# A change to a kernel

A Trainium2 kernel in raw Bass. Each change is traced through the code before it is run; then its result is given, and at the end why.

## The inputs

From the reference program:

~~~python
D_MODEL = 1024
BATCH = 1
SEQ = 2048
DEPTH = 1
DEC_BATCH = 1
DEC_SEQ = 64
PAST_LEN = 512
CHUNK = 64
D_MIX = D_MODEL
D_SSD = D_MIX // 2
P_SSD = 64
H_SSD = D_SSD // P_SSD
G_SSD = 2
HG_SSD = H_SSD // G_SSD
N_STATE = 64
CONV_W = 4
D_CONV = D_SSD + 2 * G_SSD * N_STATE
D_ATT = D_MIX - D_SSD
HD_ATT = 64
H_ATT = D_ATT // HD_ATT
Q_BLOCK = 128
D_IN = D_SSD + D_CONV + H_SSD + 3 * D_ATT + H_ATT
N_EGROUPS = 4
EXPERTS_PER_GROUP = 4
N_EXPERTS = N_EGROUPS * EXPERTS_PER_GROUP
TOP_K = 2
D_EXPERT = D_MODEL // 2
MOE_BLOCK = 256
EPS = 1e-6
NEG_BIG = -1e30
kernel_name = 'hymba_ssd_fox_hmoe_stream_step'
~~~

The reference program's inputs, by name, type and shape:

~~~text
x_prompt: float32 [1, 2048, 1024]
x_sample: float32 [1, 64, 1024]
c_prompt: float32 [1, 1024]
c_sample: float32 [1, 1024]
cache_k: float32 [1, 1, 512, 8, 64]
cache_v: float32 [1, 1, 512, 8, 64]
cache_logf: float32 [1, 1, 512, 8]
state_conv: float32 [1, 1, 3, 768]
state_ssm: float32 [1, 1, 8, 64, 64]
norm1_w: float32 [1, 1024]
w_ada: float32 [1, 1024, 6144]
b_ada: float32 [1, 6144]
w_in: float32 [1, 1024, 2832]
conv_w: float32 [1, 4, 768]
conv_b: float32 [1, 768]
dt_bias: float32 [1, 8]
a_log: float32 [1, 8]
d_skip: float32 [1, 8]
ssd_norm_w: float32 [1, 512]
f_bias: float32 [1, 8]
attn_norm_w: float32 [1, 512]
w_out: float32 [1, 1024, 1024]
norm2_w: float32 [1, 1024]
w_rg: float32 [1, 1024, 4]
b_rg: float32 [1, 4]
w_re: float32 [1, 4, 1024, 4]
b_re: float32 [1, 4, 4]
w_gate: float32 [1, 16, 1024, 512]
w_up: float32 [1, 16, 1024, 512]
w_down: float32 [1, 16, 512, 1024]
final_norm_w: float32 [1024]
w_ada_f: float32 [1024, 2048]
b_ada_f: float32 [2048]
~~~

## The kernel

This version passes the check below. Parts that the changes do not touch are left out, as marked.

~~~python
from contextlib import ExitStack
import concourse.bass as bass
from concourse import mybir
F32 = mybir.dt.float32
F32R = mybir.dt.float32r
I32 = mybir.dt.int32
U32 = mybir.dt.uint32
ACT = mybir.ActivationFunctionType
ALU = mybir.AluOpType
AX = mybir.AxisListType
P = 128
D = 1024
KD = D // P
# ... lines 14 to 17 left out
NT = NT_P + 1
# ... lines 19 to 21 left out
H = 8
HD = 64
NST = 64
# ... lines 25 to 35 left out
NG = 4
# ... lines 37 to 39 left out
R = NE + NG
# ... lines 41 to 50 left out
    def sem(name):
        handles.append(nc.alloc_semaphore(prefix + name))
        return handles[-1]
# ... lines 54 to 81 left out
        last = pe.matmul(out[q, :], c.c_pad[:, k, :], w[:, k - k0, :], start=k < 4, stop=k >= 4)
# ... lines 83 to 85 left out
        last = pe.matmul(out[:, 2 * j:2 * j + 2], both[:, j * P:(j + 1) * P], c.sel[:], start=True, stop=True)
# ... lines 87 to 91 left out
def modulation(nc, c, a, chunks, w_hi, w_lo):
    CH = MOD_CH
    NFIRST = 4
    with ExitStack() as ctx:
        sb = lambda n, s, d=F32: ctx.enter_context(nc.sbuf_tensor(n, s, d))
# ... lines 97 to 100 left out
        both = sb("both", [P, CH])
        sem = stage_semaphores(nc, ctx, "m_")
# ... lines 103 to 126 left out
        def _(act):
# ... lines 128 to 138 left out
            act.activation(c.neg_a[:], c.params[:, 2 * H:3 * H], ACT.Exp).then_inc(negA, 1)
# ... lines 140 to 143 left out
        def _(pe):
            pe.wait_ge(c_silu, 1)
            pe.transpose(ps[2][:, 0:16], srow[:], c.ident[0:16, 0:16])
            pe.transpose(ps[2][:, 128:128 + V_ALL], vrow[:], c.ident[0:V_ALL, 0:V_ALL]).then_inc(small_T, 1)
# ... lines 148 to 175 left out
def load_split_weights(ctx, nc, sem, tag, chunks, w_hi, w_lo, width):
# ... lines 177 to 188 left out
    def round_hi(act):
        for k in range(KD):
            act.wait_ge(loaded[k % RING], 16 * n_dma * (k // RING + 1))
            act.activation(w_hi[:, k, :], stage[:, k % RING, :], ACT.Copy).then_inc(rounded, 1)
    def take_lo(dve):
        for k in range(KD):
            dve.wait_ge(rounded, k + 1)
            dve.tensor_tensor(w_lo[:, k, :], stage[:, k % RING, :], w_hi[:, k, :].bitcast(F32), ALU.subtract).then_inc(split, 1)
# ... lines 197 to 202 left out
def ssd_weights(nc, ctx, a):
    rows = lambda k, lo, hi: a["w_in"][0][k * P:(k + 1) * P, lo:hi]
    chunks = [[(0, H, rows(k, CA, CA + H)), (H, DTF, rows(k, C_F, C_F + H)), (DTF, WA, rows(k, 0, CA))] for k in range(KD)]
    return chunks, [ctx.enter_context(nc.sbuf_tensor(n, [P, KD, WA], F32R)) for n in ("wa_hi", "wa_lo")]
def ssd_branch(nc, c, a, weights, qkv_weights):
    GW = WA // 3
    with ExitStack() as ctx:
        sb = lambda n, s, d=F32: ctx.enter_context(nc.sbuf_tensor(n, s, d))
        sem = stage_semaphores(nc, ctx, "a_")
        w_hi, w_lo = weights
# ... lines 213 to 215 left out
        h_hi, h_lo = sb("ah_hi", [P, KD, P], F32R), sb("ah_lo", [P, KD, P], F32R)
        zx = sb("zx", [P, WA])
        xraw = sb("xraw", [P, NC, CW - 1 + P])
        conv, xbc = sb("conv", [P, NC, P]), sb("xbc", [P, NC, P])
# ... lines 220 to 226 stand in the diff
        seg, mm = sb("seg", [P, H, P]), sb("mm", [P, H, P])
        y, yskip = sb("y", [P, DS]), sb("yskip", [P, DS])
        state, cdl = sb("state", [P, DS]), sb("cdl", [P, 4])
        ssm_rows, ssm0 = sb("ssm_rows", [P, 2, P]), sb("ssm0", [P, 2, P])
        pb = lambda n, w: ctx.enter_context(nc.psum_tensor(n, [P, w], F32))
        p_h, p_zx, p_xs, p_s, p_y = pb("p_h", 1024), pb("p_zx", 1536), pb("p_xs", 512), pb("p_s", 512), pb("p_y", 512)
        p_hv = p_h[:].rearrange("p (k t) -> p k t", t=P)
        p_acum, p_cb, p_lft = p_s[:, 0:2 * H], (p_s[:, 16:16 + P], p_y[:, P:2 * P]), p_s[0:H, 272:400]
        (x_loaded, ssq_ready, ms_ready, ln_ready, rs_ready, xn_ready, xT_done, h32_act, h32_dve, hhi_ready, hlo_ready,
         h_stored, proj_done, zx_ready, xbc_T, xraw_ready, zs_ready, conv_step, conv_ready, carried, xbc_ready, dt_step,
         dt_exp, dt_ln, dt_ready, lf_stored) = map(sem, (
# ... lines 238 to 252 stand in the diff
        def _(sp):
            sp.dma_start(x[:], a["x_prompt"][0, 0:P, :]).then_inc(x_loaded, 16)
            sp.sem_inc(y_stored, 16)
# ... lines 256 to 259 left out
            def load_x(i):
                sp.wait_ge(xn_ready, i)
                if isinstance(i, int) and i == LAST:
# ... lines 263 to 266 left out
            def step(i, nxt=True, front=True, back=True):
                if front:
                    sp.wait_ge(hlo_ready, i * 2 + 2)
                    flat = lambda t: t[:].rearrange("p k t -> p (k t)").bitcast(F32)
                    sp.dma_start(c.h_hi[bass.ds(i, 1)].rearrange("o p d -> (o p) d"), flat(h_hi)).then_inc(h_stored, 16)
                    sp.dma_start(c.h_lo[bass.ds(i, 1)].rearrange("o p d -> (o p) d"), flat(h_lo)).then_inc(h_stored, 16)
# ... lines 273 to 277 left out
                if front:
                    sp.wait_ge(dt_ready, i + 1)
                    if isinstance(i, int) and i == LAST:
# ... lines 281 to 290 left out
            for k in range(EARLY):
                qkv_weights.load(sp, k, wb_loaded)
# ... lines 293 to 298 left out
            sp.dma_start(a["conv_prompt"][0, 0], zx[P - CW + 1:P, DTF + DS:]).then_inc(conv_out, 16)
            sp.wait_ge(carried, LAST)
            with nc.allow_non_contiguous_dma(reason="three rows"):
# ... lines 302 to 307 stand in the diff
            step(NT, nxt=False, front=False)
            ssm_store(2, a["ssm_sample"])
            sp.wait_ge(conv_out, 32)
            sp.wait_ge(ssm_stored, 128)
            sp.wait_ge(y_stored, 16 * (NT + 1))
# ... lines 313 to 324 stand in the diff
            def project(i, g, back):
                if back:
                    pe.wait_ge(zx_ready, i * 3 - 2 + g)
                for k in range(KD):
# ... lines 329 to 331 left out
                    last = product3(pe, p_zx[:, g * 512:g * 512 + GW], h_hi[:, k, :], h_lo[:, k, :], w_hi[:, k, cols], w_lo[:, k, cols],
                                    k == 0, k == KD - 1)
                last.then_inc(proj_done, 1)
            def step(i, nxt=True, front=True, back=True):
                if front:
                    project(i, 0, back)
# ... lines 338 to 354 stand in the diff
                    last.then_inc(xs_T, 1)
                    pe.wait_ge(lft_ready, i)
                    pe.wait_ge(ein_step, i)
                    pe.transpose(p_y[:, 0:P], xbc[:, 4, :], c.ident[:])
                    pe.matmul(p_cb[1], xbc[NST:, 4, :], xbc[NST:, 5, :], start=True, stop=True)
                    pe.matmul(p_cb[0], xbc[0:NST, 4, :], xbc[0:NST, 5, :], start=True, stop=True).then_inc(btok_T, 1)
# ... lines 361 to 364 left out
                if back:
                    pe.wait_ge(m_ready, i)
                    pe.wait_ge(xdt_ready, i)
                    pe.wait_ge(xs_ready, i)
                    for hh in range(H):
                        cols = slice(hh * HD, (hh + 1) * HD)
                        last = pe.matmul(p_xs[:, cols], mm[:, hh, :], xdt[:, cols], start=True, stop=True)
                    last.then_inc(yd_done, 1)
                    pe.wait_ge(btok_ready, i)
                    pe.matmul(p_y[:], xbc[:, 5, :], state[:], start=True, stop=True).then_inc(yo_done, 1)
                    pe.wait_ge(xw_ready, i)
                    pe.wait_ge(lft_ready, i)
                    pe.matmul(p_s[:], b_tok[:], xw[:], start=True, stop=True).then_inc(sm_done, 1)
                if front:
                    pe.wait_ge(zx_ready, i * 3 + 3)
                    if nxt:
# ... lines 381 to 387 stand in the diff
            def ssm_out(tiles):
                pe.wait_ge(st_ready, tiles + 1)
                pe.wait_ge(y_ready, tiles + 1)
                for g in range(2):
                    for j in range(2):
                        at = (2 * g + j) * P
                        last = pe.transpose(p_y[:, at:at + P], state[:, at:at + P], c.ident[:])
# ... lines 395 to 403 left out
            for j in range(2):
                last = pe.transpose(p_xs[:, j * P:(j + 1) * P], ssm0[:, j, :], c.ident[:])
# ... lines 406 to 411 left out
        def _(act):
# ... lines 413 to 415 left out
            def scale(i):
# ... lines 417 to 419 left out
                act.activation(st[:, 3:4], st[:, 2:3], ACT.Exp, scale=-0.5).then_inc(rs_ready, 1)
            def modulate(i, group, first=False):
                act.wait_ge(xT_done, i + 2)
                for k in range(KD // 2):
                    last = act.activation(h32[:, k, :], p_hv[:, k, :], ACT.Identity, bias=c.mod_t[:, group, M_SH1 + k:M_SH1 + k + 1],
                                          scale=c.mod_t[:, group, M_SC1 + k:M_SC1 + k + 1])
                last.then_inc(h32_act, 1)
                if not first:
                    act.wait_ge(proj_done, i * 3 + 3)
                    act.wait_ge(h_stored, i * 32 + 32)
                act.wait_ge(h32_act, i + 2)
                act.activation(h_hi[:, 0:4, :], h32[:, 0:4, :], ACT.Copy).then_inc(hhi_ready, 1)
                act.wait_ge(h32_dve, i + 2)
                act.activation(h_hi[:, 4:8, :], h32[:, 4:8, :], ACT.Copy).then_inc(hhi_ready, 1)
            def step(i, nxt=True, front=True, back=True, group=0):
                if nxt:
                    square(i)
                if back:
# ... lines 438 to 441 left out
                    if not (isinstance(i, int) and i == 1):
                        act.wait_ge(yo_done, i - 1)
                    act.activation(xbc[:], conv[:], ACT.Silu).then_inc(xbc_ready, 1)
                    load_functions(nc, act, LN_EXP)
# ... lines 446 to 459 stand in the diff
                        if back and g == 0:
                            act.wait_ge(xbc_T, i)
                            act.wait_ge(dt_step, i * 9)
                            if isinstance(i, int) and i == LAST:
                                act.wait_ge(conv_out, 16)
                        act.activation(zx[:, g * GW:(g + 1) * GW], p_zx[:, g * 512:g * 512 + GW], ACT.Copy).then_inc(zx_ready, 1)
                        if g == 0:
                            act.wait_ge(dt_step, i * 9 + 3)
                            act.activation(t16[:, 3, :], t16[:, 2, :], ACT.Exp, scale=-1.0).then_inc(dt_exp, 1)
# ... lines 469 to 473 left out
                if front:
# ... lines 475 to 478 left out
                    act.activation(xraw[:, :, CW - 1:], p_hv[:, 0:NC, :], ACT.Copy).then_inc(xraw_ready, 1)
                    for q in range(NC):
                        last = act.activation(conv[:, q, :], p_hv[:, q, :], ACT.Identity, bias=c.vcol[:, V_CB + q:V_CB + q + 1],
                                              scale=c.vcol[:, V_CW + NC * (CW - 1) + q:V_CW + NC * (CW - 1) + q + 1])
                    last.then_inc(conv_first, 1)
# ... lines 484 to 504 left out
        def _(pool):
            heads = lambda t: t.rearrange("p (h d) -> p h d", d=HD)
            wide = lambda t: t.unsqueeze(2).to_broadcast([P, H, HD])
            def step(i):
                pool.wait_ge(xs_ready, i)
# ... lines 510 to 512 left out
                pool.wait_ge(e_ready, i)
                pool.wait_ge(st_ready, i)
                pool.tensor_tensor(heads(xw[:]), heads(xdt[:]), wide(e_out[:, 2 * H:]), ALU.mult).then_inc(xw_ready, 1)
# ... lines 516 to 518 left out
        def _(dve):
# ... lines 520 to 527 left out
            def modulate(i, group, first=False):
# ... lines 529 to 535 left out
                for half in range(2):
                    ks = slice(4 * half, 4 * half + 4)
                    dve.wait_ge(hhi_ready, i * 2 + 3 + half)
                    dve.tensor_tensor(h_lo[:, ks, :], h32[:, ks, :], h_hi[:, ks, :].bitcast(F32), ALU.subtract).then_inc(hlo_ready, 1)
            def step(i, nxt=True, front=True, back=True, group=0):
                if nxt and not back:
                    mean_square(i)
                if back:
                    dve.wait_ge(conv_first, i)
                    if isinstance(i, int) and i == NT:
# ... lines 546 to 557 left out
                    dve.tensor_copy(xraw[:, :, 0:CW - 1], xraw[:, :, P:P + CW - 1]).then_inc(carried, 1)
                    dve.wait_ge(s_done, i)
                    dve.tensor_copy(e_in[:, 0:2 * H], p_acum).then_inc(ein_step, 1)
# ... lines 561 to 571 stand in the diff
                    heads = lambda t: t.rearrange("p (h d) -> p h d", d=HD)
                    wide = lambda t: t.unsqueeze(2).to_broadcast([P, H, HD])
                    dve.wait_ge(xs_ready, i)
                    dve.tensor_tensor(heads(xdt[:]), heads(xs[:]), wide(dt[:]), ALU.mult).then_inc(xdt_ready, 1)
                    dve.wait_ge(btok_T, i)
                    dve.wait_ge(decay_ready, i)
                    for g in range(2):
                        last = dve.tensor_tensor(mm[:, 4 * g:4 * g + 4, :], seg[:, 4 * g:4 * g + 4, :],
                                                 p_cb[g].unsqueeze(1).to_broadcast([P, 4, P]), ALU.mult)
                    last.then_inc(m_ready, 1)
                if front:
                    dve.wait_ge(zx_ready, i * 3 + 1)
# ... lines 584 to 595 left out
                    small(lambda: dve.scalar_tensor_tensor(out=t(6), in0=t(4), scalar=-1.0, in1=t(3), op0=ALU.add, op1=ALU.subtract))
# ... lines 597 to 599 left out
                    small(lambda: dve.tensor_tensor(t(9), t(5), t(8), ALU.subtract))
# ... lines 601 to 604 left out
                    rows = slice(0, P)
                    if isinstance(i, int) and i == LAST:
                        dve.memset(dt[DEC:P, :], 0.0)
# ... lines 608 to 614 stand in the diff
                    for part, (src, done) in enumerate(((p_y, yo_done), (p_xs, yd_done))):
                        dve.wait_ge(done, i)
                        if part == 0:
                            dve.wait_ge(y_stored, i * 16)
                            dve.tensor_tensor(heads(y[:]), heads(src[:]), wide(e_out[:, 0:H]), ALU.mult).then_inc(y_step, 1)
# ... lines 620 to 627 left out
                    for g in range(2):
                        rows = slice(g * NST, (g + 1) * NST)
                        last = dve.tensor_copy(cdl[rows, :], e_out[rows, H + 4 * g:H + 4 * g + 4])
                    last.then_inc(st_step, 1)
                    dve.wait_ge(st_step, i * 2 - 1)
                    for g in range(2):
                        rows = slice(g * NST, (g + 1) * NST)
                        sv = state[rows, g * 256:(g + 1) * 256].rearrange("p (h d) -> p h d", d=HD)
                        last = dve.tensor_tensor(sv, sv, cdl[rows, :].unsqueeze(2).to_broadcast([NST, 4, HD]), ALU.mult)
# ... lines 637 to 639 left out
                    for g in range(2):
                        rows = slice(g * NST, (g + 1) * NST)
                        sv = state[rows, g * 256:(g + 1) * 256]
                        last = dve.tensor_tensor(sv, sv, p_s[rows, g * 256:(g + 1) * 256], ALU.add)
# ... lines 644 to 649 stand in the diff
            normalize(-1, first=True)
            modulate(-1, 0, first=True)
            step(0, back=False)
# ... lines 653 to 661 left out
            for g in range(2):
                rows = slice(g * NST, (g + 1) * NST)
                last = dve.tensor_copy(state[rows, g * 256:(g + 1) * 256], p_xs[rows, 0:256])
            last.then_inc(ssm0_copied, 1)
            dve.wait_ge(ssm0_copied, 1)
            step(NT, nxt=False, front=False)
EARLY = 7
class QkvWeights:
# ... lines 670 to 684 stand in the diff
        return self.raw_early[:, k, :] if k < EARLY else self.raw_late[:, k - EARLY, :]
    def load(self, sp, k, done):
        sp.dma_start(self.raw(k), self.a["w_in"][0][k * P:(k + 1) * P, C_Q:C_Q + WB]).then_inc(done, 16)
    def load_h(self, sp, c, pair, tile, done, tiles=2):
        for dst, src in ((self.h_hi, c.h_hi), (self.h_lo, c.h_lo)):
            sp.dma_start(dst[:, pair, 0:tiles].bitcast(F32).rearrange("p t k m -> p t (k m)"),
                         src[tile:tile + tiles].rearrange("t p d -> p t d")).then_inc(done, 16)
def qkv_projection(nc, c, a, weights):
# ... lines 693 to 699 left out
    for n in range(NCH + 1):
# ... lines 701 to 704 left out
        tiles += [dict(n=n, tile=4 * n + t, pair=PAIRS[n][t // 2], slot=t % 2) for t in ORDER[n]]
    NU = len(units)
    banked = [u for u in range(NU) if units[u]["kind"] != "cache"]
    cached = [u for u in range(NU) if units[u]["kind"] == "cache"]
    refill = {}
# ... lines 710 to 716 stand in the diff
    def program():
        todo = list(acts)
        u = x = 0
# ... lines 720 to 735 left out
    with ExitStack() as ctx:
        sb = lambda n, s, d=F32: ctx.enter_context(nc.sbuf_tensor("b_" + n, s, d))
        sem = stage_semaphores(nc, ctx, "b_")
        w_hi, h_hi, h_lo = weights.hi, weights.h_hi, weights.h_lo
# ... lines 740 to 743 left out
        wa, both = sb("wa", [P, 2, KD // 2, CH]), sb("both", [P, CH])
# ... lines 745 to 748 left out
        h_loaded = [sem(f"h_loaded{i}") for i in range(3)]
        (unit_done, hi_ready, k32_ready, lo_ready, v_done, v_out, kr_done, kr_out, cache_loaded) = map(sem, (
# ... lines 751 to 754 left out
        half_done, mod_copied, mod_turned, mod_biased, mod_scaled, row_T, row_out, row_stored = map(sem, (
# ... lines 756 to 758 left out
        w_loaded, w_rounded, w_split, cl_loaded, cl_turned, ones_set, summed, f_rounded, f_split, f_turned, neg_out = map(sem, (
# ... lines 760 to 769 left out
        def width(u):
            return 512 if units[u]["kind"] == "cache" else pixel_width(units[u]["n"])
        def tokens(x):
# ... lines 773 to 780 stand in the diff
                sp.dma_start(cl[:, t, :], a["cache_logf"][0, 0, t * P:(t + 1) * P, :]).then_inc(cl_loaded, 16)
            weights.load_h(sp, c, 2, 6, h_loaded[2])
            sp.dma_start(k_rows[:], a["cache_k"][0, 0, 0:2 * P].rearrange("(t p) h d -> p t (h d)", p=P)).then_inc(cache_loaded, 16)
# ... lines 784 to 808 left out
            for what, n in program():
                if what == "unit":
                    store_unit(n)
                elif what == "v":
                    if n in refill:
                        pair, tile, count = refill[n]
# ... lines 815 to 845 left out
        def _(pe):
            seen = set()
            def unit(u):
                un = units[u]
                if un["kind"] == "cache":
# ... lines 851 to 855 left out
                    for j in range(4):
                        last = pe.transpose(p_k[t % 2][:, j * P:(j + 1) * P], src[:, t % 2, j * P:(j + 1) * P], c.ident[:])
                    last.then_inc(unit_done, 1)
                    return
# ... lines 860 to 866 stand in the diff
                if b >= NB:
                    pe.wait_ge(lo_ready, banked[b - NB] + 1)
                cols = slice(j * P, (j + 1) * P)
                if len(pairs) == 2:
                    out = p_u[b % NB][:].rearrange("p (a t m) -> p a t m", t=2, m=P)
                    pick = lambda h, k: h[:, pairs[0]:pairs[1] + 1:pairs[1] - pairs[0], :, k, :]
                else:
                    out = p_u[b % NB][:, 0:P]
                    pick = lambda h, k: h[:, pairs[0], 0, k, :]
                for k in range(KD):
                    if u == 0:
                        pe.wait_ge(w_split, k + 1)
                    last = product3(pe, out, w_hi[:, k, cols], weights.lo(k)[:, cols], pick(h_hi, k), pick(h_lo, k), k == 0, k == KD - 1)
                last.then_inc(unit_done, 1)
            def times_v(x):
# ... lines 882 to 884 left out
                for k in range(KD):
                    last = product3(pe, p_v[x % 2][:], h_hi[:, t["pair"], t["slot"], k, :], h_lo[:, t["pair"], t["slot"], k, :],
                                    w_hi[:, k, 8 * P:], weights.lo(k)[:, 8 * P:], k == 0, k == KD - 1)
# ... lines 888 to 899 left out
            for what, n in program():
# ... lines 901 to 928 left out
                elif what == "rows":
                    pe.wait_ge(mod_scaled, 4)
                    pe.transpose(p_mod[:, 0:P], c.mod_t[:].rearrange("p g j -> p (g j)"), c.ident[:]).then_inc(row_T, 1)
        @block.scalar
        def _(act):
            def unit(u):
# ... lines 935 to 940 left out
                if un["kind"] == "k":
# ... lines 942 to 946 left out
                    act.activation(k32[:, un["j"] - 4, 0:w], src, ACT.Copy).then_inc(k32_ready, 1)
                act.activation(hi[:, u % RING, 0:w], src, ACT.Copy, scale=HD ** -0.5 if un["kind"] == "q" else 1.0).then_inc(hi_ready, 1)
            def take_v(x):
# ... lines 950 to 954 left out
                act.activation(v[:, x % 2, :], p_v[x % 2][:], ACT.Copy).then_inc(v_out, 1)
            def take_k(x):
# ... lines 957 to 959 left out
                act.activation(k_rows[:, x % 2, :], p_k[x % 2][:], ACT.Copy).then_inc(kr_out, 1)
            for k in range(KD):
                if k >= EARLY:
                    act.wait_ge(w_loaded, 16 * (k - EARLY + 1))
                act.activation(w_hi[:, k, :], weights.raw(k), ACT.Copy).then_inc(w_rounded, 1)
# ... lines 965 to 972 left out
        def _(dve):
            dve.memset(f_ones, 1.0)
            dve.memset(both[0:H, :], 1.0).then_inc(ones_set, 1)
            for k in range(KD):
                dve.wait_ge(w_rounded, k + 1)
                dve.tensor_tensor(weights.lo(k), weights.raw(k), w_hi[:, k, :].bitcast(F32), ALU.subtract).then_inc(w_split, 1)
            dve.wait_ge(ones_set, 1)
            for what, n in program():
                if what == "cache_f":
                    dve.wait_ge(cl_turned, 1)
                elif what == "sum":
# ... lines 984 to 987 left out
                    ones = f_ones if n == 0 else both[0:H, 0:w]
                    dve.tensor_tensor_scan(F[:, lo_:hi_], ones, src, init, ALU.mult, ALU.add).then_inc(summed, 1)
# ... lines 990 to 994 left out
                    dve.scalar_tensor_tensor(out=f_lo[:, 0:w], in0=F[:, lo_:hi_], scalar=-1.0, in1=f_hi[:, 0:w].bitcast(F32),
                                             op0=ALU.mult, op1=ALU.subtract).then_inc(f_split, 1)
# ... lines 997 to 1000 left out
                elif what == "unit":
# ... lines 1002 to 1004 left out
                    dve.scalar_tensor_tensor(out=lo[:, n % RING, 0:w], in0=bank_of(n)[:, 0:w], scalar=HD ** -0.5 if un["kind"] == "q" else 1.0,
                                             in1=hi[:, n % RING, 0:w].bitcast(F32), op0=ALU.mult, op1=ALU.subtract).then_inc(lo_ready, 1)
# ... lines 1007 to 1021 left out
def attention(nc, c, a, out_weights):
# ... lines 1023 to 1026 left out
    NPS = 3
# ... lines 1028 to 1098 left out
    with ExitStack() as ctx:
        sb = lambda n, s, d=F32: ctx.enter_context(nc.sbuf_tensor("c_" + n, s, d))
        sem = stage_semaphores(nc, ctx, "c_")
# ... lines 1102 to 1108 left out
        ident_r, ones_r = sb("ident_r", [P, P], F32R), sb("ones_r", [P, P], F32R)
# ... lines 1110 to 1112 left out
        p_s = [ctx.enter_context(nc.psum_tensor(f"c_ps{i}", [P, 512], F32)) for i in range(NPS)]
# ... lines 1114 to 1119 left out
        (pool_consts, dve_consts, masks_ready, m_done, mx_done, nm_ready, dg_ready, row_done, row_ready, s_done, exp_done, pv_done, acc_done,
         odd_out, ot_out, sums_done, sums_out, or_T, rinv_ready, o_ready) = map(sem, (
# ... lines 1122 to 1133 left out
        def _(sp):
            raw = lambda t: t.bitcast(F32)
            def load_max(h, q, k, done):
                s = h % 2
                rows = slice(h * HD, (h + 1) * HD)
# ... lines 1139 to 1141 left out
            def load(h, q, k, tiles, done, past=True):
                s = h % 2
                rows = slice(h * HD, (h + 1) * HD)
# ... lines 1145 to 1164 left out
            for h in range(H):
                if h + 2 < H:
                    wait(sp, s_done, last_item[h])
# ... lines 1168 to 1200 left out
        def _(pe):
# ... lines 1202 to 1232 left out
            def scores(i):
# ... lines 1234 to 1258 left out
                pe.matmul(out[:, cols], k2[0:ROW + 1, s, kc], q2[0:ROW + 1, s, qc], start=False, stop=True).then_inc(s_done, 1)
# ... lines 1260 to 1268 left out
            def sums(ci):
# ... lines 1270 to 1272 left out
                pe.matmul(p_o[ci % 2][0:VW, 0:w], c.ones[:, 0:VW], acc[:, ci % 2, 0:w], start=True, stop=True).then_inc(sums_done, 1)
# ... lines 1274 to 1282 left out
            pe.wait_ge(masks_ready, 1)
# ... lines 1284 to 1297 left out
        def _(act):
# ... lines 1299 to 1301 left out
            act.activation(neg_qk_r[:], c.neg_qk[:], ACT.Copy).then_inc(masks_ready, 1)
            for what, n in program():
                if what == "scores":
                    it = items[n]
                    cols = columns(it)
                    wait(act, s_done, n)
                    wait(act, pv_done, n - RING)
                    wait(act, acc_done, n - RING)
                    act.activation(pr[:, n % RING, cols], p_s[n % NPS][:, cols], ACT.Exp,
                                   bias=c.neg_f[:, it["h"], it["key"]:it["key"] + 1]).then_inc(exp_done, 1)
                elif what == "times_v" and items[n]["last"]:
# ... lines 1313 to 1317 left out
                    act.activation(odd[:, ci % 2, first:w], p_o[ci % 2][HD:, first:w], ACT.Copy).then_inc(odd_out, 1)
                elif what == "sums":
# ... lines 1320 to 1322 left out
                    act.activation(ot[HD:, n % 2, 0:w], p_o[n % 2][HD:VW, 0:w], ACT.Copy).then_inc(sums_out, 1)
        @block.vector
        def _(dve):
            def reduce(x):
# ... lines 1327 to 1346 left out
                if x == rounds[ci]["pieces"][-1]:
# ... lines 1348 to 1350 left out
                    dve.tensor_tensor(dg[:, ci % 2, 0:k, :], c.ident[:].unsqueeze(1).to_broadcast([P, k, P]),
                                      nm[:, ci % 2, 0:k].bitcast(F32).unsqueeze(2).to_broadcast([P, k, P]), ALU.mult).then_inc(dg_ready, 1)
# ... lines 1353 to 1357 left out
            for what, n in program():
# ... lines 1359 to 1374 left out
                elif what == "finish":
# ... lines 1376 to 1383 left out
                    dve.tensor_tensor(orow[:, s, r["tile0"]:r["tile0"] + k, :], out[:, :, 0:HD],
                                      rinv[:, 0:k, :].to_broadcast([P, k, HD]), ALU.mult).then_inc(o_ready, 1)
class OutWeights:
    LOADS = 3 * KD
    def __init__(self, nc, ctx, a):
        self.a = a
        with nc.sbuf_tensor("d_w_lo", [P, KD, D], F32R, side="right") as self.lo:
# ... lines 1391 to 1402 left out
def output_projection(nc, c, a, out_weights, weights, router):
    with ExitStack() as ctx:
        sb = lambda n, s, d=F32: ctx.enter_context(nc.sbuf_tensor("d_" + n, s, d))
        sem = stage_semaphores(nc, ctx, "d_")
# ... lines 1407 to 1411 left out
        rows = sb("rows", [P, 2, 3, D])
# ... lines 1413 to 1419 left out
        (mix_loaded, small_loaded, ssq, ms, ln, rs, mixn_ready, mT_done, m32_act, m32_dve, hi_ready, lo_ready, prod_done,
         gated, x2_ready, x2_stored, ssq2, ms2, ln2, rs2, h2_scaled, h2_ready, h2_stored, hT_done, hT_act, hT_dve, lg_done, lg_out,
         lgT_done, lg_ready, x_zeroed, lg_turning) = map(sem, (
# ... lines 1423 to 1427 left out
        (empty_set, iotas, zeroed, spare_zeroed, early_loaded, scattered, route_step, sub_ready, e_ready, oh_ready, gap_ready, counted,
         counts_out, dest_ready) = map(sem, ("empty_set", "iotas", "zeroed", "spare_zeroed", "early_loaded", "scattered", "route_step", "sub_ready",
# ... lines 1430 to 1448 left out
        def _(sp):
# ... lines 1450 to 1459 left out
            def step(t, s, pair):
# ... lines 1461 to 1466 left out
                if t == 0:
                    sp.wait_ge(iotas, 1)
                    sp.dma_start(c.slot_tok.rearrange("(p b) o -> p (b o)", p=P), empty[:].rearrange("p b o -> p (b o)")).then_inc(zeroed, 16)
                    sp.dma_start(c.x2[TP:, :].rearrange("p (j d) -> p j d", d=P), c.zeros[:].unsqueeze(1).to_broadcast([P, KD, P])).then_inc(spare_zeroed, 16)
# ... lines 1471 to 1478 left out
            for g in range(2):
                for r, m in enumerate((M_G1, M_SC2, M_SH2)):
                    sp.dma_start(rows[:, g, r, :], mod_row(c, g, m)).then_inc(small_loaded, 16)
# ... lines 1482 to 1564 left out
        def _(act):
# ... lines 1566 to 1568 left out
            def root2(i):
# ... lines 1570 to 1572 left out
                act.activation(st[:, 11:12], st[:, 10:11], ACT.Exp, scale=-0.5).then_inc(rs2, 1)
# ... lines 1574 to 1579 left out
            def round_m(i, s):
                wait(act, prod_done, i * 2 - 2)
                act.wait_ge(m32_act, i + 1)
                act.activation(m_hi[:, s, 0:4, :], m32[:, 0:4, :], ACT.Copy).then_inc(hi_ready, 1)
                act.wait_ge(m32_dve, i + 1)
                act.activation(m_hi[:, s, 4:8, :], m32[:, 4:8, :], ACT.Copy).then_inc(hi_ready, 1)
            def scale(i):
# ... lines 1587 to 1594 left out
                act.activation(st[:, 6:8], st[:, 4:6], ACT.Exp, scale=-0.5).then_inc(rs, 1)
            def step(t, s, pair):
# ... lines 1597 to 1603 left out
                if is_tile(t - 2):
                    act.wait_ge(hT_done, t - 1)
                    act.activation(hT[:, 0:4, :], p_t[:, 0:512].rearrange("p (k t) -> p k t", t=P), ACT.Copy).then_inc(hT_act, 1)
# ... lines 1607 to 1614 left out
                if is_tile(t - 2):
                    act.wait_ge(lg_done, t - 1)
                    wait(act, lgT_done, t - 2)
                    act.activation(lgT[:], p_l[:, 0:P], ACT.Copy).then_inc(lg_out, 1)
                if t in (-2, -1):
                    for half in (t + 2,):
                        cols = slice(half * 512, (half + 1) * 512)
                        for k in range(KD):
                            act.activation(w_hi[:, k, cols], out_weights.raw[:, k, cols], ACT.Copy).then_inc(rounded, 1)
# ... lines 1624 to 1629 left out
        def _(dve):
# ... lines 1631 to 1636 left out
            def weigh(i, s):
# ... lines 1638 to 1642 left out
                for half in range(2):
                    ks = slice(4 * half, 4 * half + 4)
                    dve.wait_ge(hi_ready, i * 2 + 1 + half)
                    dve.tensor_tensor(m_lo[:, s, ks, :], m32[:, ks, :], m_hi[:, s, ks, :].bitcast(F32), ALU.subtract).then_inc(lo_ready, 1)
            def norm2(i):
# ... lines 1648 to 1651 left out
                dve.scalar_tensor_tensor(out=h2[:], in0=x2[:], scalar=st[:, 11:12], in1=rows[:, group, 1, :], op0=ALU.mult, op1=ALU.mult).then_inc(h2_scaled, 1)
                dve.wait_ge(h2_scaled, i + 1)
                dve.tensor_tensor(h2[:], h2[:], rows[:, group, 2, :], ALU.add).then_inc(h2_ready, 1)
# ... lines 1655 to 1663 left out
            def residual(i, s, pair):
                group = 1 if isinstance(i, int) and i == LAST else 0
                wait(dve, x2_stored, i * 16)
                for half in range(2):
                    cols = slice(half * 512, (half + 1) * 512)
                    dve.wait_ge(prod_done, i * 2 + 1 + half)
                    dve.tensor_tensor(x2[:, cols], p_o[:, cols], rows[:, group, 0, cols], ALU.mult).then_inc(gated, 1)
                dve.wait_ge(gated, i * 2 + 2)
                dve.wait_ge(x_loaded[s], pair * 16 + 16)
                dve.tensor_tensor(x2[:], x2[:], x[:, s, :], ALU.add).then_inc(x2_ready, 1)
            def step(t, s, pair):
# ... lines 1675 to 1689 left out
                if t in (-2, -1):
                    for half in (t + 2,):
                        cols = slice(half * 512, (half + 1) * 512)
                        for k in range(KD):
                            dve.wait_ge(rounded, half * KD + k + 1)
                            dve.tensor_tensor(w_lo[:, k, cols], out_weights.raw[:, k, cols], w_hi[:, k, cols].bitcast(F32), ALU.subtract).then_inc(split, 1)
# ... lines 1696 to 1703 left out
                for b in range(LASTB):
                    if t == FIRST[b] + 1:
                        dve.wait_ge(e_ready, b + 1)
# ... lines 1707 to 1722 left out
            dve.tensor_reduce(fold[:], c.ident[:].rearrange("p (q r) -> p r q", q=4)[:, 0:R, :], AX.X, ALU.add).then_inc(fold_ready, 1)
# ... lines 1724 to 1726 left out
            dve.wait_ge(e_ready, LASTB + 1)
# ... lines 1728 to 1732 left out
class Router:
# ... lines 1734 to 1736 left out
        sb = lambda n, s, d=F32: ctx.enter_context(nc.sbuf_tensor("r_" + n, s, d))
# ... lines 1738 to 1758 left out
    def subtract(self, dve, then, c, batch, done):
# ... lines 1760 to 1762 left out
        dve.tensor_tensor(short(self.g4), gl, col(0).unsqueeze(2).to_broadcast([P, n, NG]), ALU.subtract).then_inc(done, 1)
    def group_exp(self, act, c, batch, done):
        gl, el, short, col = self.parts(c, batch)
        act.activation(short(self.e4), short(self.g4), ACT.Exp).then_inc(done, 1)
    def choose(self, dve, then, c, batch, done):
# ... lines 1768 to 1779 left out
        four = lambda t: t.rearrange("p t (g e) -> p t g e", e=4)
        wide = lambda t: t.unsqueeze(3).to_broadcast([P, n, NG, 4])
        pick = (lambda t, x: t[:, x]) if n < NG else (lambda t, x: t[:, :, x])
# ... lines 1783 to 1796 left out
    def gap_exp(self, act, c, batch, done):
        gl, el, short, col = self.parts(c, batch)
        act.activation(col(6), col(5), ACT.Exp).then_inc(done, 1)
# ... lines 1800 to 1848 left out
        sb = lambda n, k, f: ctx.enter_context(nc.sbuf_tensor("x_raw_" + n, [P, k, f], F32))
# ... lines 1850 to 1855 left out
        sb = lambda n, k, f, d: ctx.enter_context(nc.sbuf_tensor("x_" + n, [P, k, f], d))
# ... lines 1857 to 1862 left out
def experts(nc, c, a, weights, router):
    KF = FE // P
    with ExitStack() as ctx:
        sb = lambda n, s, d=F32: ctx.enter_context(nc.sbuf_tensor("x_" + n, s, d))
        sem = stage_semaphores(nc, ctx, "e_")
        (raw_g, g_hi, g_lo, _, _), (raw_u, u_hi, u_lo, _, _), (raw_d, d_hi, d_lo, _, _) = weights.gate, weights.up, weights.down
        src, dst, wg = sb("src", [P, 1], I32), sb("dst", [P, 1], I32), sb("wg", [P, 2], I32)
        rows, gate2 = sb("rows", [P, D]), sb("gate2", [P, D])
# ... lines 1871 to 2171 left out
        sb = lambda n, s, d=F32: ctx.enter_context(nc.sbuf_tensor("z_" + n, s, d))
        sem = stage_semaphores(nc, ctx, "z_")
# ... lines 2174 to 2238 left out
def build(nc, a):
    c = Shared()
    with ExitStack() as ctx:
        sb = lambda n, s, d=F32: ctx.enter_context(nc.sbuf_tensor(n, s, d))
        dram = lambda n, s, d=F32: nc.dram_tensor(n, s, d).ap()
        c.ident, c.ones, c.zeros = sb("ident", [P, P]), sb("ones", [P, P]), sb("zeros", [P, P])
        c.tri, c.tri_strict = sb("tri", [P, P]), sb("tri_strict", [P, P])
        c.neg_ts, c.neg_qk = sb("neg_ts", [P, P]), sb("neg_qk", [P, P])
        c.sign = sb("sign", [P, 2 * H])
        c.params = sb("params", [P, 4 * H])
        c.neg_a = sb("neg_a", [P, H])
# ... lines 2250 to 2255 left out
        c.h_hi = dram("h_hi", [NT, P, D])
        c.h_lo = dram("h_lo", [NT, P, D])
# ... lines 2258 to 2264 left out
        with ExitStack() as keep:
            c.scratch = keep.enter_context(nc.sbuf_tensor("scratch", [P, TK], F32))
            c.logf_t = c.scratch[0:H, 0:TP]
            qkv_weights = QkvWeights(nc, keep, a)
# ... lines 2269 to 2282 left out
        with ExitStack() as held:
            weights = ExpertWeights(nc, held, a)
# ... lines 2285 to 2316 left out
~~~

## The check

Each version is built for the chip and then run in the instruction-level simulator with its race detector on. The run must end, and the outputs must be finite and agree with the reference within bounds. A version can fail by a data race, a semaphore race, a deadlock, NaN or inf, wrong values, a read of memory that it has not written, or a refusal by the build. The simulator fills memory that was never written with NaN and refuses most reads of bytes that still belong to an earlier tile.

## Change 1, to the kernel above

~~~diff
--- before.py
+++ after.py
@@ -220,7 +220,9 @@
         zs = sb("zs", [P, DS])
         t16 = sb("t16", [P, 10, 2 * H])
         lf = sb("lf", [P, H])
-        dt, dA = sb("dt", [P, H]), sb("dA", [P, H])
+        dt, dA = sb("dt", [P, H]), sb("dA", [P, 64])
+        pick, acT, neg_ac = sb("pick", [64, H], F32R), sb("acT", [64, P], F32R), sb("neg_ac", [P, H])
+        ident_r, mask_r = sb("a_ident_r", [P, P], F32R), sb("a_mask_r", [P, P], F32R)
         e_in, e_out = sb("e_in", [P, 3 * H]), sb("e_out", [P, 3 * H])
         xs, xdt, xw = sb("xs", [P, DS]), sb("xdt", [P, DS]), sb("xw", [P, DS])
         b_tok = sb("b_tok", [P, P])
@@ -238,15 +240,18 @@
             "x_loaded", "ssq_ready", "ms_ready", "ln_ready", "rs_ready", "xn_ready", "xT_done", "h32_act", "h32_dve",
             "hhi_ready", "hlo_ready", "h_stored", "proj_done", "zx_ready", "xbc_T", "xraw_ready", "zs_ready", "conv_step",
             "conv_ready", "carried", "xbc_ready", "dt_step", "dt_exp", "dt_ln", "dt_ready", "lf_stored"))
-        (xs_T, btok_T, s_done, at_done, xs_ready, btok_ready, ein_step, ein_ready, e_ready, seg_ready, decay_ready, m_ready,
+        (xs_T, btok_T, s_done, at_done, xs_ready, btok_ready, ein_step, ein_ready, e_ready, decay_ready, m_ready,
          xdt_ready, xw_ready, yd_done, yo_done, sm_done, y_step, y_ready, y_stored, st_step, st_ready, lft_ready) = map(sem, (
-            "xs_T", "btok_T", "s_done", "at_done", "xs_ready", "btok_ready", "ein_step", "ein_ready", "e_ready", "seg_ready",
+            "xs_T", "btok_T", "s_done", "at_done", "xs_ready", "btok_ready", "ein_step", "ein_ready", "e_ready",
             "decay_ready", "m_ready", "xdt_ready", "xw_ready", "yd_done", "yo_done", "sm_done", "y_step", "y_ready",
             "y_stored", "st_step", "st_ready", "lft_ready"))
         (x_zeroed, carry_zeroed, conv_out, conv_in, ssm_in, ssm_T, ssm_copied, ssm_stored, ssm0_T, ssm0_copied) = map(sem, (
             "x_zeroed", "carry_zeroed", "conv_out", "conv_in", "ssm_in", "ssm_T", "ssm_copied", "ssm_stored", "ssm0_T",
             "ssm0_copied"))
+        ac_done, ac_rounded, ac_split, neg_ac_ready, masks_ready = map(sem, ("ac_done", "ac_rounded", "ac_split", "neg_ac_ready", "masks_ready"))
+        p_ac = p_y[0:64, 256:384]
         skip_ready, wb_loaded, conv_first = sem("skip_ready"), sem("wb_loaded"), sem("conv_first")
+        qh_loaded = sem("qh_loaded")
         block = ctx.enter_context(nc.Block())
         LAST = NT - 1
         @block.sync
@@ -302,6 +307,10 @@
                 for q in range(NC):
                     sp.dma_start(xraw[:, q, 0:CW - 1], a["state_conv"][0, 0].rearrange("i (q p) -> q p i", p=P)[q]).then_inc(conv_in, 16)
             step(LAST, nxt=False)
+            sp.wait_ge(proj_done, 3 * NT)
+            sp.wait_ge(h_stored, 32 * 8)
+            for pair, tile in ((0, 0), (1, 2)):
+                qkv_weights.load_h(sp, c, pair, tile, qh_loaded)
             sp.wait_ge(zx_ready, 3 * LAST + 3)
             sp.dma_start(a["conv_sample"][0, 0], zx[DEC - CW + 1:DEC, DTF + DS:]).then_inc(conv_out, 16)
             ssm_store(1, a["ssm_prompt"])
@@ -313,12 +322,13 @@
             sp.wait_ge(h_stored, 32 * NT)
             sp.wait_ge(lf_stored, 16 * NT)
             sp.wait_ge(wb_loaded, 16 * EARLY)
+            sp.wait_ge(qh_loaded, 16 * 4)
         @block.tensor
         def _(pe):
             def turn_x(i, back):
                 pe.wait_ge(xn_ready, i + 2)
                 if back:
-                    pe.wait_ge(seg_ready, i)
+                    pe.wait_ge(decay_ready, i)
                 for k in range(KD):
                     last = pe.transpose(p_h[:, k * P:(k + 1) * P], xn[:, k * P:(k + 1) * P], c.ident[:])
                 last.then_inc(xT_done, 1)
@@ -338,17 +348,22 @@
                 if back:
                     pe.wait_ge(dt_ready, i)
                     pe.wait_ge(st_ready, i)
-                    pe.matmul(p_s[:, 0:H], c.tri[:], dA[:], start=True, stop=True)
-                    pe.matmul(p_s[:, H:2 * H], c.ones[:], dA[:], start=True, stop=True)
+                    pe.matmul(p_ac, dA[:], c.tri[:], start=True, stop=True).then_inc(ac_done, 1)
+                    pe.matmul(p_s[:, 0:H], c.tri[:], dA[:, 0:H], start=True, stop=True)
+                    pe.matmul(p_s[:, H:2 * H], c.ones[:], dA[:, 0:H], start=True, stop=True)
                     pe.transpose(p_lft, lf[:], c.ident[:]).then_inc(s_done, 1)
-                    pe.wait_ge(conv_first, i)
-                    for hh in range(H):
-                        last = pe.matmul(p_h[:, hh * P:(hh + 1) * P], dA[:, hh:hh + 1].to_broadcast([P, P]), c.tri[:],
-                                         start=True, stop=True)
-                    last.then_inc(at_done, 1)
                 if front:
                     project(i, 1, back)
                 if back:
+                    pe.wait_ge(conv_first, i)
+                    pe.wait_ge(masks_ready, 1)
+                    pe.wait_ge(ac_split, i)
+                    for b in range(2):
+                        four = slice(b * 512, b * 512 + 512)
+                        pe.matmul(p_h[:, four].rearrange("p (h t) -> p h t", t=P), ident_r[:], mask_r[:].unsqueeze(1).to_broadcast([P, 4, P]), start=True, stop=False)
+                        for hh in range(4 * b, 4 * b + 4):
+                            last = pe.matmul(p_h[:, hh * P:(hh + 1) * P], pick[:, hh:hh + 1].to_broadcast([64, P]), acT[:], start=False, stop=hh % 4 == 3)
+                    last.then_inc(at_done, 1)
                     pe.wait_ge(xbc_ready, i)
                     for q in range(4):
                         last = pe.transpose(p_xs[:, q * P:(q + 1) * P], xbc[:, q, :], c.ident[:])
@@ -381,7 +396,7 @@
                         pe.wait_ge(h32_act, i + 2)
                         pe.wait_ge(h32_dve, i + 2)
                     elif back:
-                        pe.wait_ge(seg_ready, i)
+                        pe.wait_ge(decay_ready, i)
                     for q in range(NC):
                         last = pe.transpose(p_h[:, q * P:(q + 1) * P], zx[:, DTF + DS + q * P:DTF + DS + (q + 1) * P], c.ident[:])
                     last.then_inc(xbc_T, 1)
@@ -446,14 +461,21 @@
                 if nxt:
                     scale(i)
                 if back:
+                    act.wait_ge(ac_done, i)
+                    act.activation(acT[:], p_ac, ACT.Copy).then_inc(ac_rounded, 1)
+                    act.wait_ge(ein_ready, i)
+                    act.activation(e_out[:], e_in[:], ACT.Exp).then_inc(e_ready, 1)
+                    act.wait_ge(neg_ac_ready, i)
+                    act.wait_ge(at_done, i)
+                    if not (isinstance(i, int) and i == 1):
+                        act.wait_ge(m_ready, i - 1)
+                    for hh in range(H):
+                        last = act.activation(seg[:, hh, :], p_h[:, hh * P:(hh + 1) * P], ACT.Exp, bias=neg_ac[:, hh:hh + 1])
+                    last.then_inc(decay_ready, 1)
                     act.wait_ge(xs_T, i)
                     act.activation(xs[:], p_xs[:], ACT.Copy).then_inc(xs_ready, 1)
                     act.wait_ge(btok_T, i)
                     act.activation(b_tok[:], p_y[:, 0:P], ACT.Copy).then_inc(btok_ready, 1)
-                    act.wait_ge(ein_ready, i)
-                    act.activation(e_out[:], e_in[:], ACT.Exp).then_inc(e_ready, 1)
-                    act.wait_ge(seg_ready, i)
-                    act.activation(seg[:], seg[:], ACT.Exp).then_inc(decay_ready, 1)
                 if front:
                     for g in range(3):
                         act.wait_ge(proj_done, i * 3 + 1 + g)
@@ -561,11 +583,11 @@
                     dve.tensor_copy(c.logf_t[:, bass.ds(i * P - P, P)], p_lft).then_inc(lft_ready, 1)
                     dve.wait_ge(ein_step, i)
                     dve.tensor_tensor(e_in[:, 2 * H:], e_in[:, H:2 * H], e_in[:, 0:H], ALU.subtract).then_inc(ein_ready, 1)
-                    dve.wait_ge(at_done, i)
-                    for hh in range(H):
-                        last = dve.scalar_tensor_tensor(out=seg[:, hh, :], in0=p_h[:, hh * P:(hh + 1) * P], scalar=e_in[:, hh:hh + 1],
-                                                        in1=c.neg_ts[:], op0=ALU.subtract, op1=ALU.add)
-                    last.then_inc(seg_ready, 1)
+                    if not (isinstance(i, int) and i == 1):
+                        dve.wait_ge(decay_ready, i - 1)
+                    dve.tensor_scalar(neg_ac[:], e_in[:, 0:H], -1.0, None, ALU.mult).then_inc(neg_ac_ready, 1)
+                    dve.wait_ge(ac_rounded, i)
+                    dve.tensor_tensor(acT[32:64, :], p_ac[32:64, :], acT[32:64, :].bitcast(F32), ALU.subtract).then_inc(ac_split, 1)
                 if nxt:
                     normalize(i)
                 if back:
@@ -608,7 +630,8 @@
                         dve.memset(dA[DEC:P, :], 0.0)
                         rows = slice(0, DEC)
                     dve.tensor_copy(dt[rows, :], t(0)[rows, 0:H])
-                    dve.tensor_tensor(dA[rows, :], t(0)[rows, 0:H], c.neg_a[rows, :], ALU.mult).then_inc(dt_ready, 1)
+                    dve.tensor_tensor(dA[rows, 0:H], t(0)[rows, 0:H], c.neg_a[rows, :], ALU.mult)
+                    dve.tensor_tensor(dA[rows, 32:32 + H], t(0)[rows, 0:H], c.neg_a[rows, :], ALU.mult).then_inc(dt_ready, 1)
                 if nxt:
                     modulate(i, group)
                 if back:
@@ -644,6 +667,10 @@
                     last.then_inc(st_ready, 1)
             dve.memset(xraw[:, :, 0:CW - 1], 0.0).then_inc(conv_step, 1)
             dve.memset(state[:], 0.0).then_inc(st_ready, 1)
+            dve.memset(dA[:], 0.0)
+            dve.tensor_tensor(pick[:], c.ident[0:64, 0:H], c.ident[0:64, 32:32 + H], ALU.add)
+            dve.tensor_copy(ident_r[:], c.ident[:])
+            dve.tensor_copy(mask_r[:], c.neg_ts[:]).then_inc(masks_ready, 1)
             dve.sem_inc(y_ready, 1)
             dve.wait_ge(conv_step, 1)
             mean_square(-1)
@@ -670,15 +697,17 @@
     def __init__(self, nc, ctx, a):
         self.a = a
         self.raw_early, self.lo_early = self.overlay(nc, ctx, "early", EARLY)
+        with nc.sbuf_tensor("b_h_hi", [P, 3, 2, KD, P], F32R) as self.h_hi, nc.sbuf_tensor("b_h_lo", [P, 3, 2, KD, P], F32R) as self.h_lo:
+            pass
     def overlay(self, nc, ctx, name, slices):
         with nc.sbuf_tensor(f"wb_raw_{name}", [P, slices, WB], F32) as raw:
             pass
         return raw, ctx.enter_context(nc.sbuf_tensor(f"wb_lo_{name}", [P, slices, WB], F32R))
     def complete(self, nc, ctx):
         sb = lambda n, s: ctx.enter_context(nc.sbuf_tensor(n, s, F32R))
+        self.h_place = ctx.enter_context(nc.sbuf_tensor("b_h_place", [P, 2, 3, 2, KD, P], F32))
         self.hi = sb("wb_hi", [P, KD, WB])
         self.raw_late, self.lo_late = self.overlay(nc, ctx, "late", KD - EARLY)
-        self.h_hi, self.h_lo = sb("b_h_hi", [P, 3, 2, KD, P]), sb("b_h_lo", [P, 3, 2, KD, P])
     def lo(self, k):
         return self.lo_early[:, k, :] if k < EARLY else self.lo_late[:, k - EARLY, :]
     def raw(self, k):
@@ -710,7 +739,7 @@
     for n, pair, tile, count in ((0, 0, 4, 2), (0, 1, 8, 2), (1, 2, 10, 2), (1, 0, 12, 2), (2, 1, 14, 2), (2, 2, 16, 1)):
         last = max(x for x, t in enumerate(tiles) if t["n"] == n and t["pair"] == pair)
         refill[last] = (pair, tile, count)
-    arrived = {(0, 0): 1, (0, 1): 1, (1, 2): 1, (1, 0): 2, (2, 1): 2, (2, 2): 2, (3, 0): 3, (3, 1): 3, (4, 2): 3}
+    arrived = {(0, 0): 0, (0, 1): 0, (1, 2): 1, (1, 0): 1, (2, 1): 1, (2, 2): 2, (3, 0): 2, (3, 1): 2, (4, 2): 3}
     sums = [(0, SEQ), (TP, TK), (SEQ, TP)]
     early_acts = {0: [("cache_f", 0), ("sum", 0)], 1: [("sum", 1)], 2: [("sum", 2)], 3: [("turn_f", 0)]}
     acts = [(what, n) for n in range(4, 16) for what in ("first", "second", "turn")] + [("rows", 0)]
@@ -773,8 +802,6 @@
             return P if tiles[x]["n"] < NCH else DEC
         @block.sync
         def _(sp):
-            weights.load_h(sp, c, 0, 0, h_loaded[0])
-            weights.load_h(sp, c, 1, 2, h_loaded[1])
             for k in range(EARLY, KD):
                 weights.load(sp, k, w_loaded)
             for t in range(PAST // P):
@@ -860,7 +887,7 @@
                 n, j = un["n"], un["j"]
                 pairs = PAIRS[n]
                 for pair in pairs:
-                    if (n, pair) not in seen:
+                    if arrived[n, pair] and (n, pair) not in seen:
                         pe.wait_ge(h_loaded[pair], 32 * arrived[n, pair])
                     seen.add((n, pair))
                 b = banked.index(u)
~~~

### Trace

1. Hunks in order.
   - Buffers: `dA` grows to [P,64]; `pick`, `acT`, `neg_ac`, `ident_r`, `mask_r` are new.
   - Semaphores: `seg_ready` goes; `ac_done`, `ac_rounded`, `ac_split`, `neg_ac_ready`, `masks_ready`, `qh_loaded` come. `p_ac` is p_y[0:64, 256:384].
   - SP: after `step(LAST)`, four loads of h pairs 0 and 1, and a final wait for 64.
   - PE: a `p_ac` matmul; the decay matmuls move behind `project(i, 1)` and become a mask matmul plus `pick` matmuls into p_h; `decay_ready` replaces `seg_ready`.
   - ACT: rounds `acT`, then does eight Exps with bias into `seg`.
   - DVE: `neg_ac`, the low half of `acT`, two `dA` writes, constants.
   - QkvWeights: h_hi/h_lo are placed early and reserved later by `h_place`; `arrived` shifts and two loads go.

2. Values. `dA` holds the same eight columns at 0:8 and 32:40, zeros elsewhere. `p_ac`[h,t] = sum_k dA[k,h] tri[k,t], so rows h and 32+h hold the same cumulative sum. ACT writes rounded values to all 64 rows, and DVE replaces rows 32:64 with the value minus its rounding. `pick` has ones at (h,h) and (32+h,h), so its broadcast column gives hi plus lo on every output partition. The identity matmul adds the mask, and the bias subtracts the sum at s. The removed code formed the same a[t] - a[s] + mask. The sign and precision hold.

3. Are all bytes of `dA` written before PE reads columns 8:32 and 40:64? `dve.memset(dA[:], 0.0)` precedes every `dt_ready` on the in-order DVE queue, and PE waits `dt_ready`. At LAST the memset covers rows 64:128 over all columns, and the two writes cover rows 0:64. Overwriting `dA` in front of step i follows `s_done` i, whose transpose is issued after all `dA` matmuls. This closes.

4. Accumulation in p_h. For b=0, the mask matmul writes columns 0:512 with start=True, one full bank; hh=0..3 then add with start=False. For b=1, the same in the second bank. The Trainium skill's PSUM page says first_mm clears the whole bank's bits and later matmuls add where they are set. No second start falls inside a group. Operands on both sides are F32R, output widths are 512 and 128, and K is 64 on both operands of `pick`. Their writers output F32R.

5. Waits on p_h. The decay matmuls wait `conv_first` i (ACT has read the taps), then `masks_ready` and `ac_split`. The next writer, `turn_x`, waits `decay_ready` i, after the last Exp. When nxt is false, the xbc transposes wait `decay_ready` too.

6. Cycle question at i=1. PE: `ac_done`, `s_done`, then project(1,1), needing zx_ready >= 2; step 0 gave 3. At general i the need is 3i-1 and 3i are present. ACT: acT needs `ac_done`; `e_out` needs `ein_ready`; Exp needs `neg_ac_ready` and `at_done`. DVE: `ein_ready` comes before `neg_ac`, then `ac_rounded` 1, then the split. PE then fires `at_done`. Nothing in this chain needs `xs_ready` or `zx_ready` of the same step. At i=2, DVE waits `decay_ready` 1 and ACT waits `m_ready` 1, both from the previous step. No cycle.

7. Reuse. `seg` is rewritten after `m_ready` i-1. `neg_ac` is rewritten after `decay_ready` i-1. `acT` is rewritten after ACT itself waited `at_done` i-1. The partition-32 start on DVE is the same for PSUM input, SBUF input and output.

8. The p_y bank in the loop. The `p_ac` write follows `st_ready` i, which DVE raises after reading p_y for y in the previous step. ACT reads `p_ac`, DVE reads it after `ac_rounded`, and PE's next p_y write (the B transpose) follows the `ac_split` wait. No two engines meet in the bank.

9. The p_y bank at step NT. `ssm_out` on LAST transposes into all 512 columns of p_y. The new `p_ac` write in step(NT) waits `dt_ready` NT (given in front of LAST) and `st_ready` NT, reached at the end of LAST's state update. Neither follows the evacuation of those transposes. The old first p_y write stood behind `xbc_ready`, `lft_ready` and `ein_step` of NT, which are later. So safety needs a PE wait such as `ssm_copied` between `ssm_out` and step(NT). Those lines (395 to 403, 406 to 411) are left out, as is the copying engine's code. This stays the open risk; the printed lines prove neither side.

10. Early h loads. h_hi is at X and h_lo at X+24576; pairs 0 and 1 end at X+16384 and X+40960. `wa_hi` takes 8*1296*4 = 41472 bytes and, if allocated next as its order of use suggests, covers both. Its last reads end with proj_done = 3*NT, which SP waits for, and NT front steps give exactly that. `h_stored` >= 256 covers tiles 0 to 3, since ACT waits for each tile's 32 before reusing h_hi. `qh_loaded` reaches 4*16 = 64, matching the final wait. SP holds back nothing the projections need: the first conv_out store is issued earlier.

11. Later stage. `h_place` is 2*3*2*8*128*4 = 49152 bytes, twice 24576, and is allocated first in `complete`, so it reserves X if the stack is back at X; the build lines are left out. `arrived`: pair 0 gets tiles 4 (count 1) and 12 (2); pair 1 gets 8 (1) and 14 (2); pair 2 gets 6 (1), 10 (2) and 16 (3). The new dictionary says this for every entry, and zero entries skip the wait after data landed in the earlier block.

12. Space. SSD grows by 224+32+512+32+512+512 = 1824 bytes. The total cannot be formed from the printed lines.

13. Weighing. Values, semaphores, bank groups and overlay counts close. The riskiest new access is the `p_ac` write to p_y: in the loop it is closed by `pe.wait_ge(st_ready, i)`, while at step NT it depends on unprinted waits. The forecast is a pass; if it fails, a data race on p_y after `ssm_out` is likeliest.

Verdict before the run: it passes the check (chance of passing: 66 in 100).

### Result

The version failed with a data race.

~~~text
PsumBankConflict: PSUM bank conflict (core 0): DVE READ(p_y) and the earlier Activation READ(p_y) both use PSUM bank 7, partitions 0-31, and nothing orders them: the earlier instruction is Activation instruction #69 and engine DVE is only synchronized with Activation instructions through #68.
Prior Instruction I-1132 : ACT Activation wait:S[a_btok_T]>=R[Activation_Activation___fori_1086_i_snap_1089] out=[dt.float32@b_tok_set:[[128, 128], [1, 128]]] in=[dt.float32@p_y_set:[[512, 128], [1, 128]], 0, 1, 0] func=ActivationFunctionType.Copy  update:S[a_btok_ready]++1
Current Instruction I-1477 : DVE TensorTensor out=[dt.float32@mm_set+512:[[1024, 128], [1, 512]]] in=[dt.float32@seg_set+512:[[1024, 128], [1, 512]], dt.float32@p_y_set+128:[[512, 128], [0, 4], [1, 128]]] op=AluOpType.mult  update:S[a_m_ready]++1
~~~

## Trying a fix

The message pairs Activation's `b_tok` copy of `p_y[:, 0:P]` (#69) with DVE's `mm` product, which reads `p_cb[1]`, `p_y[:, P:2 * P]`: different columns, one bank 7. DVE is synchronized only through Activation #68. It waits `btok_T` and `decay_ready`. Formerly ACT copied `b_tok` before raising `decay_ready`. The change's ACT hunk moves the Exps ahead of the xs and `b_tok` copies, so `decay_ready` and `xs_ready` no longer cover that copy. Step 8 missed this pair. DVE must wait `btok_ready`, which also implies `btok_T`; the moved Exps can stay. Step 9's earlier `p_ac` write likewise lost the cover of `xbc_ready` at NT; a wait for `ssm_copied` likely supplies it, resting on left-out copy code.

~~~diff
--- before.py
+++ after.py
@@ -349,4 +349,6 @@
                     pe.wait_ge(dt_ready, i)
                     pe.wait_ge(st_ready, i)
+                    if isinstance(i, int) and i == NT:
+                        pe.wait_ge(ssm_copied, 1)
                     pe.matmul(p_ac, dA[:], c.tri[:], start=True, stop=True).then_inc(ac_done, 1)
                     pe.matmul(p_s[:, 0:H], c.tri[:], dA[:, 0:H], start=True, stop=True)
@@ -596,5 +598,5 @@
                     dve.wait_ge(xs_ready, i)
                     dve.tensor_tensor(heads(xdt[:]), heads(xs[:]), wide(dt[:]), ALU.mult).then_inc(xdt_ready, 1)
-                    dve.wait_ge(btok_T, i)
+                    dve.wait_ge(btok_ready, i)
                     dve.wait_ge(decay_ready, i)
                     for g in range(2):
~~~

`btok_ready` i follows PE's B transpose and ACT's copy, neither of which needs `m_ready` i, so the new DVE wait orders both bank readers without a cycle. The `ssm_copied` wait should be met before step NT, but its count and producer are not printed; a count above one would leave it short. No storage is added. Later risks are the early h overlay, the space total and a fault that the first race hid. A pass is more likely than not. Chance of passing: 68 in 100.

The patched version passed the check.

The pass confirms the cure, by simulator and not on a chip: `dve.wait_ge(btok_ready, i)` orders the two reads. "`decay_ready` and `xs_ready` no longer cover that copy" is half false: the xs copy stood before the `b_tok` copy in the old order too, so `xs_ready` did not cover it. The `ssm_copied` wait guesses at left-out lines; the pass does not show that it is needed.

## Why change 1 failed

The rule that decides is on the Trainium skill's PSUM page: two engines must not access one bank and quadrant at once, even for two reads of disjoint columns. It measured ScalarE and VectorE reads colliding, with mostly wrong data. Before the change, ACT's in-order queue put the `decay_ready` increment behind the copy. A run on a chip would be harmed whenever the reads overlap; how often they do here was not measured.

The trace in hindsight. Step 8 went wrong: "No two engines meet in the bank." It followed `p_ac` only as far as the B transpose and did not list the later readers of p_y. Step 5 used `decay_ready` for p_h alone. No step asked what else the moved increment had covered, although the printed hunk shows it passing from below the `btok_ready` line to above it.

Step 13 repeated the error when it said that semaphores close. It named p_y after `ssm_out` as the likeliest race, while the reported one lies in the per-tile product into `mm`. The patched version adds a wait for step 9's risk, so its pass does not show that the wait was needed.

The recounts hold: 41472 bytes for `wa_hi`, 49152 for `h_place`, 1824 bytes of growth, `qh_loaded` at 64, and a `zx_ready` need of 3i-1 against 3i.

To carry over. When a change moves an instruction that increments a semaphore ahead of others on its engine, list what each waiter had been ordered behind through it. For PSUM, compare by bank and quadrant, including two reads of disjoint columns by different engines.
